# A change to a kernel

A Trainium2 kernel in Tile. Each change is traced through the code before it is run; then its result is given, and at the end why.

## The inputs

From the reference program:

~~~python
D_MODEL = 1024
BATCH = 1
SEQ = 2048
DEPTH = 1
N_META = 16
PAD = 128
BLOCK_Q = 128
EPS = 1e-6
NEG = -1e30
FOX_HEADS = 8
FOX_DH = 64
FOX_WIDTH = FOX_HEADS * FOX_DH
GLA_HEADS = 4
GLA_DK = 64
GLA_DV = 128
GLA_KW = GLA_HEADS * GLA_DK
GLA_WIDTH = GLA_HEADS * GLA_DV
GLA_RANK = 16
GLA_GATE_NORM = 16.0
GLA_CHUNK = 16
LRU_WIDTH = 2 * GLA_WIDTH
LRU_BLOCKS = 8
LRU_BS = LRU_WIDTH // LRU_BLOCKS
CONV_W = 4
LRU_C = 8.0
D_MIX = FOX_WIDTH + GLA_WIDTH + LRU_WIDTH
COL_SIZES = (FOX_WIDTH, FOX_WIDTH, FOX_WIDTH, FOX_HEADS, FOX_WIDTH,
             GLA_KW, GLA_KW, GLA_WIDTH, GLA_RANK, GLA_WIDTH,
             LRU_WIDTH, LRU_WIDTH)
D_IN = 3 * FOX_WIDTH + FOX_HEADS + FOX_WIDTH + 2 * GLA_KW + GLA_WIDTH + GLA_RANK + GLA_WIDTH + 2 * LRU_WIDTH
kernel_name = "hybrid_fox_gla_rglru_parallel_heads"
_first_inputs = setup_inputs
_narrow_inputs = setup_inputs
~~~

The reference program's inputs, by name, type and shape:

~~~text
x: float32 [1, 2048, 1024]
meta: float32 [16, 1024]
pre_g: float32 [1, 1024]
w_in: float32 [1, 1024, 5656]
b_f: float32 [1, 8]
w_a2: float32 [1, 16, 256]
b_a: float32 [1, 256]
gla_norm_g: float32 [1, 512]
conv_w: float32 [1, 4, 1024]
conv_b: float32 [1, 1024]
w_r: float32 [1, 8, 128, 128]
b_r: float32 [1, 1024]
w_i: float32 [1, 8, 128, 128]
b_i: float32 [1, 1024]
lru_lambda: float32 [1, 1024]
w_out: float32 [1, 2048, 1024]
post_g: float32 [1, 1024]
~~~

## The kernel

This version passes the check below.

~~~python
from contextlib import ExitStack
from itertools import chain
import numpy as np
import concourse.bass as bass
import concourse.tile as tile
from concourse import mybir
F32 = mybir.dt.float32
F32R = mybir.dt.float32r
BF16 = mybir.dt.bfloat16
F16 = mybir.dt.float16
I32 = mybir.dt.int32
U8 = mybir.dt.uint8
AF = mybir.ActivationFunctionType
ALU = mybir.AluOpType
AX = mybir.AxisListType
PSUM = bass.MemoryType.PSUM
DRAM = bass.MemoryType.DRAM
P = 128
D = 1024
KT = D // P
NM = 16
SEQ = 2048
T = NM + SEQ
CH = 512
NCH = SEQ // CH
NMIX = 2048
EPS = 1e-6
NEG = -1e30
FOX_Q, FOX_K, FOX_V, FOX_F, FOX_G = 0, 512, 1024, 1536, 1544
GLA_Q, GLA_K, GLA_V, GLA_A, GLA_G = 2056, 2312, 2568, 3080, 3096
LRU_X, LRU_G = 3608, 4632
NWB, RAWB = 6, 3
CHUNKS = [(0, NM)] + [(NM + CH * c, CH) for c in range(NCH)]
LEVELS = (64, 32, 16, 8, 4, 2, 1)
GROUPS = {}
_cols = []
def _add(name, start):
    GROUPS[name] = len(_cols)
    _cols.append(start)
for _p in range(2):
    _add(("gq", _p), GLA_Q + P * _p)
    _add(("gk", _p), GLA_K + P * _p)
    for _h in range(2):
        _add(("gv", _p, _h), GLA_V + 256 * _p + P * _h)
    for _h in range(2):
        _add(("gg", _p, _h), GLA_G + 256 * _p + P * _h)
for _p in range(4):
    _add(("fq", _p), FOX_Q + P * _p)
    _add(("fk", _p), FOX_K + P * _p)
    _add(("fv", _p), FOX_V + P * _p)
    _add(("fg", _p), FOX_G + P * _p)
for _p in range(8):
    _add(("lx", _p), LRU_X + P * _p)
    _add(("lg", _p), LRU_G + P * _p)
V_PREG, V_CONVB, V_BR, V_BI, V_LAM, V_CONVW = 0, 8, 16, 24, 32, 40
V_BA, V_GN, V_BF = 72, 74, 78
NVEC = 79
NCONST = 1408
FIRST = 3
FILL = (30, 23, 23, 22)
class Ctx:
    pass
LP = [(0, 272), (272, 448), (720, 448), (1168, 448), (1616, 448)]
OT = NMIX // P
BUFS = {"A0": 6, "A1": 6, "A2": 6, "A3": 6, "B0": 2, "B1": 2, "B2": 2, "B3": 2, "V": 6, "G": 2, "R": 1,
        "T": 4, "M": 1, "MV": 1, "YG": 2, "RS": 2, "ZS": 1, "ZA": 2, "PT": 8, "ED": 1, "Z": 1, "WH": 1, "WL": 1, "XC": 4, "X": 16, "L0": 4, "L1": 4, "L2": 2, "L3": 2, "L4": 6}
def unit(k, tag, shape, dt=F32, name=None):
    wide = tag in ("T", "Z", "WH", "WL")
    n = 1
    for d in shape[1:]:
        n *= d
    full = k.wk.tile([P, 2 * CH if wide else CH], dt, name=name or tag, tag=tag, bufs=BUFS[tag])
    ap = full[0:shape[0], 0:n]
    if len(shape) == 3:
        ap = ap.rearrange("p (a b) -> p a b", b=shape[2])
    return ap
PBUFS = {"pj": 2, "mx": 2, "st": 3, "pv": 1}
def bank(k, tag="pj"):
    return k.ps.tile([P, CH], F32, name=tag, bufs=PBUFS[tag])
def blocks(ps):
    return ps.rearrange("p (i t) -> p i t", t=P)
def carve(k, words):
    k.used += words
    assert k.used <= NCONST
    return k.const[:, k.used - words:k.used]
def small(k, name, shape, bufs=4, dt=F32):
    words = 1
    for d in shape[1:]:
        words *= d
    if name not in k.rings:
        k.rings[name] = [carve(k, words) for _ in range(bufs)]
    ring = k.rings[name]
    ring.append(ring.pop(0))
    ap = ring[-1][0:shape[0]].bitcast(dt)
    return ap.rearrange("p (a b) -> p a b", b=shape[2]) if len(shape) == 3 else ap
def drain(g):
    for _ in g:
        pass
def merge(main, fill, n_main, n_fill):
    done = 0
    for i in range(n_main):
        next(main, None)
        while done * n_main < (i + 1) * n_fill:
            next(fill, None)
            done += 1
    drain(main)
    drain(fill)
def hybrid_kernel(tc, xT, x, w_grp, w_fa, vecs, w_a2, w_r, w_i, w_out, post_g, masks, out, yD=None):
    nc = tc.nc
    with ExitStack() as es:
        k = Ctx()
        k.nc, k.tc = nc, tc
        k.ins = dict(xT=xT, x=x, w_grp=w_grp, w_fa=w_fa, vecs=vecs, w_a2=w_a2, w_r=w_r, w_i=w_i,
                     w_out=w_out, post_g=post_g, masks=masks, out=out)
        k.const = es.enter_context(tc.tile_pool(name="const", bufs=1)).tile([P, NCONST], F32, name="consts")
        k.used, k.rings = 0, {}
        k.ps = es.enter_context(tc.tile_pool(name="ps", bufs=1, space=PSUM))
        k.dram = es.enter_context(tc.tile_pool(name="dram", bufs=1, space=DRAM))
        k.yD = yD if yD is not None else k.dram.tile([NMIX, SEQ], F32, name="yD")
        k.cD = k.dram.tile([2, 8, T], F32, name="cD")
        k.rowD = k.dram.tile([6 * NCH, 2, 2, CH], F32, name="rowD")
        k.zD = k.dram.tile([8, T], F32, name="zD")
        k.laD = k.dram.tile([2, P, T], F32, name="laD")
        k.xp = es.enter_context(tc.tile_pool(name="xhat", bufs=1))
        k.wp = es.enter_context(tc.tile_pool(name="wts", bufs=2))
        k.wk = es.enter_context(tc.tile_pool(name="work", bufs=1))
        k.w = {}
        k.st = {}
        k.begun, k.todo, k.wbegun, k.ybegun = [], [], [], []
        setup_constants(k)
        norm = normalise(k)
        next(norm)
        next(norm)
        jobs = []
        order = [(t, c) for c in range(len(LP)) for t in range(3)]
        order += [(t, c) for t in range(3, 8) for c in range(len(LP))]
        load = {(0, 4): [("lx", 3), ("lg", 3)], (3, 0): [("lx", 4), ("lg", 4)]}
        for t in range(4, 7):
            load[t, 0] = [("lx", t + 1), ("lg", t + 1)]
        load[6, 0] = load[6, 0] + ["fa"]
        load[7, 0] = [("gk", 0), ("gv", 0, 0), ("gv", 0, 1)]
        load[7, 4] = [("gq", 0), ("gg", 0, 0), ("gg", 0, 1)]
        fa = {(6, 2): 0, (6, 4): 1, (7, 0): 2, (7, 1): 3, (7, 2): 4}
        for j, (t, c) in enumerate(order):
            flush = t == 2 if t < 3 else (j - 14) % 2 == 0
            jobs.append((load.get((t, c), []), lru_project(k, t, c), lru_mix(k, t, c, flush or j == 39), 4, 6))
            if (t, c) in fa:
                f = fa[t, c]
                jobs.append(([], fa_project(k, f), fa_mix(k, f), 4, 6))
        gla0, sums = len(jobs), forget_sums(k)
        for hp in range(2):
            for c in range(-1, NCH):
                load = {(0, 2): [("gk", 1), ("gv", 1, 0), ("gv", 1, 1), ("gq", 1), ("gg", 1, 0), ("gg", 1, 1)],
                        (1, 2): [("fk", 0), ("fv", 0), ("fq", 0), ("fg", 0)]}
                jobs.append((load.get((hp, c), []), gla_project(k, hp, c),
                             gla_mix(k, hp, c) if c >= 0 else gla_meta(k, hp), 8 if c >= 0 else 1, 24 if c >= 0 else 10))
        for p in range(4):
            for c in range(NCH):
                load = {}
                if p < 3:
                    load = {1: [("fk", p + 1), ("fv", p + 1)], 3: [("fq", p + 1), ("fg", p + 1)]}
                jobs.append((load.get(c, []), fox_prepare(k, p, c), fox_attend(k, p, c), 4 * c + 5,
                             FILL[c]))
        drain(jobs[0][1])
        for i, (_, _, mix, n_main, _) in enumerate(jobs):
            if i + 1 < len(jobs):
                _, prep, _, _, n_fill = jobs[i + 1]
            else:
                prep, n_fill = out_begin(k), 10
            k.todo += jobs[i][0]
            if i != gla0:
                post(k, 0 if len(k.todo) >= 4 else 2)
            if i % 3 != 1:
                next(norm, None)
            if i == 12:
                load_consts(k)
            if gla0 < i <= gla0 + 2:
                next(sums, None)
            if i >= len(jobs) - 2:
                y_end(k)
                y_begin(k, i - len(jobs) + 2)
            merge(mix, prep, n_main, n_fill)
        project_out(k)
def setup_constants(k):
    nc = k.nc
    k.vec = carve(k, NVEC)
    nc.sync.dma_start(out=k.vec, in_=k.ins["vecs"])
    k.ident = carve(k, P)
    k.identb = carve(k, P // 2).bitcast(BF16)
    k.trib = carve(k, P // 2).bitcast(BF16)
    k.triq = carve(k, P // 2).bitcast(BF16)
    k.ones = carve(k, P)
    nc.vector.memset(k.ones, 1.0)
    k.eps = carve(k, 1)
    nc.vector.memset(k.eps, EPS)
    tmp = unit(k, "R", [P, P], name="tmp")
    nc.gpsimd.affine_select(out=k.ident, in_=k.ones, pattern=[[-1, P]], base=0, channel_multiplier=1,
                            compare_op=ALU.is_equal, fill=0.0)
    nc.vector.tensor_copy(k.identb, k.ident)
    nc.vector.memset(tmp, 0.0)
    nc.gpsimd.affine_select(out=k.trib, in_=tmp, pattern=[[1, P]], base=0, channel_multiplier=-1,
                            compare_op=ALU.is_ge, fill=NEG)
    nc.gpsimd.affine_select(out=k.triq, in_=tmp, pattern=[[-1, P]], base=0, channel_multiplier=1,
                            compare_op=ALU.is_ge, fill=NEG)
    lam = k.vec[:, V_LAM:V_LAM + 8]
    t1 = carve(k, 8)
    k.ca = carve(k, 8)
    k.nca = carve(k, 8)
    nc.scalar.activation(t1, lam, AF.Abs)
    nc.scalar.activation(t1, t1, AF.Exp, scale=-1.0)
    nc.scalar.activation(t1, t1, AF.Ln, bias=1.0)
    nc.vector.tensor_scalar(out=k.ca, in0=lam, scalar1=-1.0, scalar2=0.0, op0=ALU.mult, op1=ALU.max)
    nc.vector.tensor_tensor(k.ca, k.ca, t1, op=ALU.add)
    nc.vector.tensor_single_scalar(k.nca, k.ca, 4.0, op=ALU.mult)
    nc.vector.tensor_single_scalar(k.ca, k.ca, -4.0, op=ALU.mult)
    k.hb = carve(k, 16)
    nc.vector.tensor_single_scalar(k.hb, k.vec[:, V_BR:V_BR + 16], 0.5, op=ALU.mult)
def load_consts(k):
    nc = k.nc
    k.masks = carve(k, (len(LEVELS) - 2) * P // 4).bitcast(U8).rearrange("p (l t) -> p l t", t=P)
    mf = unit(k, "T", [P, len(LEVELS), P], name="mf")
    nc.sync.dma_start(out=mf, in_=k.ins["masks"])
    nc.gpsimd.tensor_copy(k.masks, mf[:, 2:, :])
    k.mask0 = carve(k, P)
    nc.gpsimd.tensor_tensor(k.mask0, mf[:, 0, :], mf[:, 1, :], op=ALU.add)
    nc.gpsimd.tensor_tensor(k.mask0, k.mask0, k.ident, op=ALU.add)
def pow2_scale(k, sq, scale, inv, mul=None):
    nc = k.nc
    n = sq.shape[1]
    b = small(k, "p2b", [P, n], dt=I32)
    nc.vector.tensor_single_scalar(b, sq.bitcast(I32), 0x7F800000, op=ALU.bitwise_and)
    nc.vector.tensor_scalar(out=b, in0=b, scalar1=-0.5, scalar2=float(205 << 23), op0=ALU.mult, op1=ALU.add)
    si = scale.bitcast(I32)
    nc.vector.tensor_single_scalar(si, b, 0x7F800000, op=ALU.bitwise_and)
    nc.vector.tensor_scalar(out=inv.bitcast(I32), in0=si, scalar1=-1.0, scalar2=float(254 << 23),
                            op0=ALU.mult, op1=ALU.add)
    if mul is not None:
        nc.vector.tensor_scalar(out=inv, in0=inv, scalar1=mul, scalar2=None, op0=ALU.mult)
def normalise(k):
    nc = k.nc
    k.xh = k.xp.tile([P, KT, T], F16, name="xh")
    k.xl = k.xp.tile([P, KT, T], F16, name="xl")
    g = k.vec[:, V_PREG:V_PREG + 8]
    g2 = small(k, "g2", [P, 8], bufs=1)
    gm = small(k, "gm", [P, 2], bufs=1)
    nc.vector.tensor_tensor(g2, g, g, op=ALU.mult)
    nc.vector.tensor_reduce(gm[:, 0:1], g2, axis=AX.X, op=ALU.max)
    gp = bank(k, "mx")
    nc.tensor.transpose(out=gp[0:1, 0:P], in_=gm[:, 0:1], identity=k.ident)
    gr = small(k, "gr", [1, 2], bufs=1)
    nc.vector.tensor_reduce(gr[:, 0:1], gp[0:1, 0:P], axis=AX.X, op=ALU.max)
    nc.vector.tensor_single_scalar(gr[:, 0:1], gr[:, 0:1], 1024.0, op=ALU.mult)
    gb = bank(k, "mx")
    nc.tensor.matmul(out=gb[:, 0:1], lhsT=k.ones[0:1, :], rhs=gr[:, 0:1], start=True, stop=True)
    sx = small(k, "sx", [P, 1], bufs=1)
    k.isx = carve(k, 1)
    pow2_scale(k, gb[:, 0:1], sx, k.isx)
    gs = small(k, "gs", [P, 8], bufs=1)
    nc.vector.tensor_scalar(out=gs, in0=g, scalar1=sx, scalar2=None, op0=ALU.mult)
    for c, (u0, n) in enumerate(LP):
        u = slice(u0, u0 + n)
        xr = [unit(k, "X", [P, n], name="xr") for kt in range(KT)]
        sq = []
        for kt in range(KT):
            nc.sync.dma_start(out=xr[kt], in_=k.ins["xT"][:, kt, u])
        if c == 0:
            for nm in (("lx", 0), ("lg", 0), ("lx", 1), ("lg", 1), ("lx", 2), ("lg", 2)):
                load_begin(k, nm)
        for kt in range(KT):
            if kt % 2 == 0:
                sq.append(unit(k, "T", [P, 2, n], name="sq"))
            nc.scalar.activation(sq[-1][:, kt % 2, :], xr[kt], AF.Square)
        eng = nc.vector if c == 0 else nc.gpsimd
        eng.tensor_tensor(sq[0], sq[0], sq[1], op=ALU.add)
        eng.tensor_tensor(sq[2], sq[2], sq[3], op=ALU.add)
        nc.vector.tensor_tensor(sq[0], sq[0], sq[2], op=ALU.add)
        nc.vector.tensor_tensor(sq[0][:, 0, :], sq[0][:, 0, :], sq[0][:, 1, :], op=ALU.add)
        if c:
            yield
        ps = bank(k, "mx")
        nc.tensor.matmul(out=ps[:, 0:n], lhsT=k.ones, rhs=sq[0][:, 0, :], start=True, stop=True)
        rs = unit(k, "R", [P, n], name="rs")
        nc.scalar.activation(rs, ps[:, 0:n], AF.Sqrt, scale=1.0 / D, bias=k.eps)
        nc.vector.reciprocal(rs, rs)
        if c == 0:
            load_end(k)
            load_end(k)
        for kt in range(KT):
            nc.vector.scalar_tensor_tensor(out=xr[kt], in0=xr[kt], scalar=gs[:, kt:kt + 1], in1=rs,
                                           op0=ALU.mult, op1=ALU.mult)
            nc.scalar.copy(out=k.xh[:, kt, u], in_=xr[kt])
            eng = nc.gpsimd if kt % 2 else nc.vector
            eng.tensor_tensor(k.xl[:, kt, u], xr[kt], k.xh[:, kt, u], op=ALU.subtract)
        if c == 0:
            load_end(k)
            load_end(k)
        yield
def load_begin(k, nm):
    nc = k.nc
    cols, src = (48, k.ins["w_fa"]) if nm == "fa" else (P, k.ins["w_grp"][GROUPS[nm]])
    raw = k.wp.tile([P, KT, P], F32, name="raw", bufs=RAWB)[:, :, 0:cols]
    nc.sync.dma_start(out=raw, in_=src)
    whl = k.wp.tile([P, 2, KT, P], F16, name="whl", bufs=NWB)
    wh, wl = whl[:, 0, :, 0:cols], whl[:, 1, :, 0:cols]
    k.begun.append((nm, raw, wh, wl, squares(k, [(raw, wl)])))
def load_end(k):
    nc = k.nc
    nm, raw, wh, wl, ss = k.begun.pop(0)
    sc, inv = scale_of(k, ss, mul=k.isx)
    hinv = small(k, "hinv", [P, 1], bufs=8)
    nc.vector.tensor_single_scalar(hinv, inv, 0.5, op=ALU.mult)
    nc.scalar.activation(wh, raw, AF.Copy, scale=sc)
    nc.vector.scalar_tensor_tensor(out=wl, in0=raw, scalar=sc, in1=wh, op0=ALU.mult, op1=ALU.subtract)
    k.w[nm] = wh, wl, inv, hinv
def post(k, n=1):
    while k.begun:
        load_end(k)
    for _ in range(min(n, len(k.todo))):
        load_begin(k, k.todo.pop(0))
def squares(k, tiles):
    ss = small(k, "ss", [P, 2], bufs=6)[:, 0:len(tiles)]
    for i, (raw, junk) in enumerate(tiles):
        k.nc.scalar.activation(junk.bitcast(BF16), raw, AF.Square, accum_out=ss[:, i:i + 1])
    return ss
def scale_of(k, ss, mul=None):
    nc = k.nc
    n = ss.shape[1]
    ps = bank(k, "mx")
    for i in range(n):
        nc.tensor.matmul(out=ps[:, 0:1], lhsT=k.ones, rhs=ss[:, i:i + 1], start=i == 0, stop=i == n - 1)
    sc = small(k, "sc", [P, 1])
    inv = small(k, "inv", [P, 1], bufs=20)
    pow2_scale(k, ps[:, 0:1], sc, inv, mul=mul)
    return sc, inv
def proj_cm(k, ps, w, u0, n, m=P):
    nc = k.nc
    i = 0
    for kt in range(KT):
        for a, b in ((w[0], k.xh), (w[0], k.xl), (w[1], k.xh)):
            nc.tensor.matmul(out=ps, lhsT=a[:, kt, 0:m], rhs=b[:, kt, u0:u0 + n], start=i == 0, stop=i == 23)
            i += 1
            if i in (8, 16):
                yield
def proj_tm(k, ps, w, u0, m):
    nc = k.nc
    i = 0
    for kt in range(KT):
        for a, b in ((k.xh, w[0]), (k.xh, w[1]), (k.xl, w[0])):
            nc.tensor.matmul(out=ps, lhsT=a[:, kt, u0:u0 + m], rhs=b[:, kt, :], start=i == 0, stop=i == 23)
            i += 1
def rows_spread(k, i, ps):
    nc = k.nc
    D = k.rowD[i]
    zs = unit(k, "ZS", [P, CH], name="zs")
    nc.scalar.copy(out=zs, in_=ps)
    for h in range(2):
        nc.sync.dma_start(out=D[0, h:h + 1, :], in_=zs[64 * h:64 * h + 1, :])
    zt = small(k, "zt", [P, 8], bufs=2)
    nc.sync.dma_start(out=zt, in_=D[0].rearrange("h (q e) -> (h q) e", e=8))
    return D, zt
def rows_back(k, D, zt):
    k.nc.sync.dma_start(out=D[1].rearrange("h (q e) -> (h q) e", e=8), in_=zt)
def silu_gate(k, ps, hinv, out):
    nc = k.nc
    nc.scalar.activation(out, ps, AF.Tanh, scale=hinv)
    nc.vector.scalar_tensor_tensor(out=out, in0=out, scalar=1.0, in1=ps, op0=ALU.add, op1=ALU.mult)
def lru_project(k, t, c):
    nc = k.nc
    wx, wg = k.w["lx", t], k.w["lg", t]
    st = k.st
    u0, n = LP[c]
    if c == 0 and t % 4 == 0:
        wri = unit(k, "Z", [P, 8, P], name="wri")
        for i in range(4):
            nc.sync.dma_start(out=wri[:, 2 * i, :], in_=k.ins["w_r"][t + i])
            nc.sync.dma_start(out=wri[:, 2 * i + 1, :], in_=k.ins["w_i"][t + i])
        hi = unit(k, "WH", [P, 8, P], dt=F32R, name="wrih")
        lo = unit(k, "WL", [P, 8, P], dt=F32R, name="wril")
        nc.scalar.copy(out=hi, in_=wri)
        nc.vector.tensor_tensor(lo, wri, hi.bitcast(F32), op=ALU.subtract)
        st["wri"] = hi, lo
    if c == 0:
        st["w", t] = [w[:, 2 * (t % 4):2 * (t % 4) + 2, :] for w in st["wri"]]
    ps = bank(k)
    yield from proj_cm(k, ps[:, 0:n], wx, u0, n)
    lx = unit(k, "B0", [P, 3 + n], name="lx")
    if c == 0:
        nc.gpsimd.memset(lx[:, 0:3], 0.0)
    else:
        nc.gpsimd.tensor_copy(lx[:, 0:3], st["lx", t])
    nc.scalar.activation(lx[:, 3:3 + n], ps[:, 0:n], AF.Copy, scale=wx[2])
    if c + 1 < len(LP):
        st["lx", t] = small(k, "lxc", [P, 3])
        nc.gpsimd.tensor_copy(st["lx", t], lx[:, n:n + 3])
    cw = lambda j: k.vec[:, V_CONVW + 8 * j + t:V_CONVW + 8 * j + t + 1]
    xc = unit(k, "L0", [P, n], name="xc")
    nc.vector.tensor_scalar(out=xc, in0=lx[:, 3:3 + n], scalar1=cw(3), scalar2=k.vec[:, V_CONVB + t:V_CONVB + t + 1],
                            op0=ALU.mult, op1=ALU.add)
    for j in range(3):
        nc.vector.scalar_tensor_tensor(out=xc, in0=lx[:, j:j + n], scalar=cw(j), in1=xc, op0=ALU.mult, op1=ALU.add)
    xch, xcl = (unit(k, "XC", [P, n], dt=F32R, name="xcs") for _ in range(2))
    nc.scalar.copy(out=xch, in_=xc)
    nc.gpsimd.tensor_tensor(xcl, xc, xch.bitcast(F32), op=ALU.subtract)
    yield
    ps = bank(k)
    yield from proj_cm(k, ps[:, 0:n], wg, u0, n)
    st["job"] = st.get("job", 0) + 1
    gate = unit(k, f"B{1 + st['job'] % 3}", [P, n], name="gate")
    silu_gate(k, ps[:, 0:n], wg[3], gate)
    st["c", t, c] = xc, xch, xcl, gate
    yield
def lru_mix(k, t, c, flush):
    nc = k.nc
    st = k.st
    u0, n = LP[c]
    xc, xch, xcl, gate = st.pop(("c", t, c))
    ca, nca = k.ca[:, t:t + 1], k.nca[:, t:t + 1]
    yield
    g = []
    for gi in range(2):
        pg = bank(k, "st")
        wh, wl = (w[:, gi, :] for w in st["w", t])
        for i, (a, b) in enumerate(((wh, xch), (wl, xch), (wh, xcl))):
            nc.tensor.matmul(out=pg[:, 0:n], lhsT=a, rhs=b, start=i == 0, stop=i == 2)
        x = unit(k, f"L{1 + gi}", [P, n], name="gt")
        nc.scalar.activation(x, pg[:, 0:n], AF.Tanh, scale=0.5, bias=k.hb[:, 8 * gi + t:8 * gi + t + 1])
        g.append(x)
    yield
    a, v = (unit(k, "L4", [P, n], name=nm) for nm in ("a", "v"))
    nc.scalar.activation(a, g[0], AF.Exp, scale=ca, bias=ca)
    nc.scalar.activation(g[0], g[0], AF.Tanh, scale=nca, bias=nca)
    nc.gpsimd.tensor_tensor(v, a, a, op=ALU.mult)
    nc.vector.scalar_tensor_tensor(out=v, in0=v, scalar=1.0, in1=g[0], op0=ALU.add, op1=ALU.mult)
    nc.vector.scalar_tensor_tensor(out=xc, in0=g[1], scalar=1.0, in1=xc, op0=ALU.add, op1=ALU.mult)
    yield
    st.setdefault("lru", []).append((t, c, a, v, xc, g[0], gate))
    if not flush:
        return
    jobs = st.pop("lru")
    for _, _, _, v, _, _, _ in jobs:
        nc.scalar.activation(v, v, AF.Sqrt, scale=0.25)
    for t, c, a, v, xc, h, gate in jobs:
        u0, n = LP[c]
        nc.gpsimd.tensor_tensor(v, v, xc, op=ALU.mult)
        nc.vector.tensor_tensor_scan(h, a, v, 0.0 if c == 0 else st["h", t], op0=ALU.mult, op1=ALU.add)
        if c + 1 < len(LP):
            st["h", t] = small(k, "hc", [P, 1])
            nc.vector.tensor_copy(st["h", t], h[:, n - 1:n])
        y = unit(k, "L3", [P, n], name="yl")
        nc.vector.scalar_tensor_tensor(out=y, in0=h, scalar=k.w["lg", t][3], in1=gate, op0=ALU.mult, op1=ALU.mult)
        a0 = max(u0, NM)
        nc.sync.dma_start(out=k.yD[1024 + P * t:1024 + P * t + P, a0 - NM:u0 + n - NM], in_=y[:, a0 - u0:n])
    yield
def fa_project(k, c):
    u0, n = CHUNKS[c]
    ps = bank(k)
    yield from proj_cm(k, ps[0:48, 0:n], k.w["fa"], u0, n, m=48)
    nc, w = k.nc, k.w["fa"]
    ga = unit(k, "A3", [48, n], name="ga")
    nc.vector.tensor_scalar(out=ga[32:48, :], in0=ps[32:48, 0:n], scalar1=w[2][32:48], scalar2=None, op0=ALU.mult)
    zf = unit(k, "A3", [8, n], name="zf")
    nc.scalar.activation(zf, ps[0:8, 0:n], AF.Identity, scale=w[2][0:8], bias=k.vec[0:8, V_BF:V_BF + 1])
    nc.sync.dma_start(out=k.zD[:, u0:u0 + n], in_=zf)
    k.st["fa", c] = ga
    yield
def fa_mix(k, c):
    nc = k.nc
    u0, n = CHUNKS[c]
    ga = k.st.pop(("fa", c))
    wa2 = unit(k, "A2", [48, 256], name="wa2")
    nc.sync.dma_start(out=wa2[32:48, :], in_=k.ins["w_a2"])
    yield
    z = unit(k, "T", [P, 2, n], name="z")
    for hp in range(2):
        pz = bank(k, "st")
        nc.tensor.matmul(out=pz[:, 0:n], lhsT=wa2[32:48, P * hp:P * hp + P], rhs=ga[32:48, :], start=True, stop=True)
        nc.scalar.activation(z[:, hp, :], pz[:, 0:n], AF.Identity, bias=k.vec[:, V_BA + hp:V_BA + hp + 1])
    yield
    log_sigmoid(k, z, unit(k, "T", [P, 2, n], name="e"))
    nc.sync.dma_start(out=k.laD[:, :, u0:u0 + n].rearrange("h p n -> p h n"), in_=z)
    yield
def log_sigmoid(k, z, e):
    nc = k.nc
    nc.scalar.activation(e, z, AF.Abs)
    nc.scalar.activation(e, e, AF.Exp, scale=-1.0)
    nc.scalar.activation(e, e, AF.Ln, bias=1.0)
    nc.vector.scalar_tensor_tensor(out=z, in0=z, scalar=0.0, in1=e, op0=ALU.min, op1=ALU.subtract)
def forget_sums(k):
    nc = k.nc
    nb = P // 8
    bl = T // nb
    z, e, cs = (unit(k, "A0", [P, bl], name="zc") for _ in range(3))
    nc.sync.dma_start(out=z, in_=k.zD.rearrange("h (i t) -> (h i) t", t=bl))
    log_sigmoid(k, z, e)
    nc.vector.tensor_tensor_scan(cs, k.ones[:, 0:1].to_broadcast([P, bl]), z, 0.0, op0=ALU.mult, op1=ALU.add)
    before = unit(k, "G", [P, P], name="before")
    nc.gpsimd.affine_select(out=before, in_=k.ones, pattern=[[1, P]], base=0, channel_multiplier=-1,
                            compare_op=ALU.is_gt, fill=0.0)
    nc.gpsimd.affine_select(out=before, in_=before, pattern=[[-nb, 8], [0, nb]], base=0, channel_multiplier=1,
                            compare_op=ALU.is_ge, fill=0.0)
    yield
    ps = bank(k, "mx")
    nc.tensor.matmul(out=ps[:, 0:1], lhsT=before, rhs=cs[:, bl - 1:bl], start=True, stop=True)
    off = small(k, "off", [P, 1], bufs=1)
    nc.vector.tensor_copy(off, ps[:, 0:1])
    nc.vector.tensor_scalar(out=cs, in0=cs, scalar1=off, scalar2=-8.0, op0=ALU.add, op1=ALU.mult)
    hi = unit(k, "G", [P, bl], dt=F32R, name="chi")
    lo = unit(k, "R", [P, bl], dt=F32R, name="clo")
    nc.vector.tensor_copy(hi, cs)
    nc.vector.tensor_tensor(lo, cs, hi.bitcast(F32), op=ALU.subtract)
    for i, part in enumerate((hi, lo)):
        nc.sync.dma_start(out=k.cD[i].rearrange("h (i t) -> (h i) t", t=bl), in_=part.bitcast(F32))
def gla_project(k, hp, c):
    nc = k.nc
    meta = c < 0
    u0, n = CHUNKS[c + 1]
    nb, bl = (1, NM) if meta else (4, P)
    w = [k.w[nm] for nm in (("gk", hp), ("gv", hp, 0), ("gv", hp, 1))]
    last = lambda: post(k) if c >= 0 else None
    d = {}
    k.st["g", hp, c] = d
    la = unit(k, "V", [P, n], name="la")
    nc.sync.dma_start(out=la, in_=k.laD[hp, :, u0:u0 + n])
    b = unit(k, "G", [P, n], name="b")
    for i in range(nb):
        s = slice(i * bl, (i + 1) * bl)
        nc.vector.tensor_tensor_scan(b[:, s], k.ones[:, 0:bl], la[:, s], 0.0, op0=ALU.mult, op1=ALU.add)
    ps = bank(k)
    yield from proj_cm(k, ps[:, 0:n], w[0], u0, n)
    last()
    ks = unit(k, "B0", [P, n], name="ks")
    nc.vector.tensor_scalar(out=ks, in0=ps[:, 0:n], scalar1=w[0][2], scalar2=None, op0=ALU.mult)
    yield
    bv = b.rearrange("p (i t) -> p i t", t=bl)
    ed = unit(k, "ED", [P, n], name="ed")
    nc.gpsimd.tensor_tensor(ed.rearrange("p (i t) -> p i t", t=bl), bv[:, :, bl - 1:bl].to_broadcast([P, nb, bl]), bv,
                            op=ALU.subtract)
    nc.scalar.activation(ed, ed, AF.Exp, scale=1.0 / 16.0)
    nc.gpsimd.tensor_tensor(ed, ks, ed, op=ALU.mult)
    V = []
    for h in range(2):
        ps = blocks(bank(k))
        for i in range(nb):
            proj_tm(k, ps[0:bl, i, :], w[1 + h], u0 + i * bl, bl)
            yield
        last()
        v = unit(k, "A2", [P, 4, P], name="gv")
        nc.scalar.activation(v[0:bl, 0:nb, :], ps[0:bl, 0:nb, :], AF.Copy, scale=w[1 + h][2][0:bl])
        V.append(v)
    tp = blocks(bank(k, "mx"))
    for i in range(nb):
        nc.tensor.transpose(out=tp[0:bl, i, :], in_=ed[:, i * bl:(i + 1) * bl], identity=k.ident)
    kT = unit(k, "R", [P, 4, P], name="kT")
    nc.scalar.copy(out=kT[0:bl, 0:nb, :], in_=tp[0:bl, 0:nb, :])
    d.update(b=b, ks=ks, V=V, kT=kT)
    if meta:
        return
    wq = k.w["gq", hp]
    ps = bank(k)
    yield from proj_cm(k, ps, wq, u0, n)
    last()
    qs = unit(k, "B1", [P, n], name="qs")
    nc.vector.tensor_scalar(out=qs, in0=ps, scalar1=wq[2], scalar2=0.125, op0=ALU.mult, op1=ALU.mult)
    eb = unit(k, "B3", [P, n], name="eb")
    nc.scalar.activation(eb, b, AF.Exp, scale=1.0 / 16.0)
    qd = unit(k, "B2", [P, n], name="qd")
    nc.gpsimd.tensor_tensor(qd, qs, eb, op=ALU.mult)
    yield
    gate = []
    for h in range(2):
        wg = k.w["gg", hp, h]
        ps = bank(k)
        yield from proj_cm(k, ps, wg, u0, n)
        last()
        g = unit(k, "A3", [P, n], name="gate")
        silu_gate(k, ps, wg[3], g)
        gate.append(g)
        yield
    d.update(qs=qs, eb=eb, qd=qd, gate=gate)
def gla_update(k, d, nb, bl):
    nc = k.nc
    up = blocks(bank(k, "mx"))
    for i in range(nb):
        for h in range(2):
            hs = slice(64 * h, 64 * h + 64)
            nc.tensor.matmul(out=up[hs, i, :], lhsT=d["kT"][0:bl, i, hs], rhs=d["V"][h][0:bl, i, :],
                             start=True, stop=True)
    return up
def gla_meta(k, hp):
    d = k.st.pop(("g", hp, -1))
    up = gla_update(k, d, 1, NM)
    S = unit(k, "V", [P, 4, P], name="S")
    k.nc.vector.tensor_copy(S[:, 0, :], up[:, 0, :])
    k.st["S"] = S
    yield
def gla_mix(k, hp, c):
    nc = k.nc
    d = k.st.pop(("g", hp, c))
    b, ks, qs, V, gate, qd, eb = (d[x] for x in ("b", "ks", "qs", "V", "gate", "qd", "eb"))
    up = gla_update(k, d, 4, P)
    S = k.st["S"]
    nS = unit(k, "V", [P, 4, P], name="S")
    for i in range(4):
        nc.vector.scalar_tensor_tensor(out=S[:, i + 1, :] if i < 3 else nS[:, 0, :], in0=S[:, i, :],
                                       scalar=eb[:, i * P + P - 1:i * P + P], in1=up[:, i, :],
                                       op0=ALU.mult, op1=ALU.add)
    k.st["S"] = nS
    at = [unit(k, "A1", [P, 4, P], name="at") for _ in range(2)]
    v4 = lambda ap, C: ap.rearrange("p (i two t) -> p i two t", two=2, t=C)
    def level(C):
        x = unit(k, "A0", [P, CH], name="lv")
        xv, b4 = v4(x, C), v4(b, C)
        r = b4[:, :, 0, C - 1:C].to_broadcast([P, CH // (2 * C), C])
        nc.gpsimd.tensor_tensor(xv[:, :, 0, :], r, b4[:, :, 0, :], op=ALU.subtract)
        nc.gpsimd.tensor_tensor(xv[:, :, 1, :], b4[:, :, 1, :], r, op=ALU.subtract)
        nc.scalar.activation(x, x, AF.Exp, scale=1.0 / 16.0)
        nc.vector.tensor_tensor(xv[:, :, 0, :], xv[:, :, 0, :], v4(ks, C)[:, :, 0, :], op=ALU.mult)
        nc.vector.tensor_tensor(xv[:, :, 1, :], xv[:, :, 1, :], v4(qs, C)[:, :, 1, :], op=ALU.mult)
        return x
    for li, C in enumerate((0,) + LEVELS[2:]):
        if C:
            xk = xq = level(C)
        else:
            xk, xq = ks, qs
            wide = [(W, level(W)) for W in LEVELS[:2]]
        sps = [blocks(bank(k, "st")) for _ in range(2)]
        for h in range(2):
            for i in range(4):
                hs, s = slice(64 * h, 64 * h + 64), slice(i * P, i * P + P)
                nc.tensor.matmul(out=sps[h][:, i, :], lhsT=xk[hs, s], rhs=xq[hs, s], start=True, stop=True)
        if not C:
            yield
        for h in range(2):
            hs = slice(64 * h, 64 * h + 64)
            if C:
                nc.vector.copy_predicated(at[h], k.masks[:, li - 1:li, :].to_broadcast([P, 4, P]), sps[h])
                continue
            for W, x in wide:
                for i in range(4):
                    for s0 in range(0, P, 2 * W):
                        nc.tensor.matmul(out=sps[h][s0:s0 + W, i, s0 + W:s0 + 2 * W],
                                         lhsT=x[hs, i * P + s0:i * P + s0 + W],
                                         rhs=x[hs, i * P + s0 + W:i * P + s0 + 2 * W], start=True, stop=True)
            nc.vector.tensor_tensor(at[h], sps[h], k.mask0.unsqueeze(1).to_broadcast([P, 4, P]), op=ALU.mult)
        yield
    y = [unit(k, "YG", [P, CH], name="yg") for _ in range(2)]
    gn = small(k, "gn", [P, 2])
    ss = bank(k, "mx")
    for h in range(2):
        hs, hd = slice(64 * h, 64 * h + 64), 2 * hp + h
        o = bank(k, "pv")
        for i in range(4):
            s = slice(i * P, i * P + P)
            nc.tensor.matmul(out=o[:, s], lhsT=V[h][:, i, :], rhs=at[h][:, i, :], start=True, stop=False)
            nc.tensor.matmul(out=o[:, s], lhsT=S[hs, i, :], rhs=qd[hs, s], start=False, stop=True)
        sq = unit(k, "V", [P, CH], name="sq")
        nc.scalar.activation(sq, o, AF.Square)
        nc.vector.tensor_tensor(gn[:, h:h + 1], k.vec[:, V_GN + hd:V_GN + hd + 1], k.w["gg", hp, h][3], op=ALU.mult)
        nc.vector.scalar_tensor_tensor(out=y[h], in0=o, scalar=gn[:, h:h + 1], in1=gate[h],
                                       op0=ALU.mult, op1=ALU.mult)
        nc.tensor.matmul(out=ss[hs, :], lhsT=k.ones[:, 0:64], rhs=sq, start=True, stop=True)
    D, zt = rows_spread(k, 4 * NCH + NCH * hp + c, ss)
    nc.scalar.activation(zt, zt, AF.Sqrt, scale=1.0 / P, bias=k.eps)
    nc.vector.reciprocal(zt, zt)
    rows_back(k, D, zt)
    for h in range(2):
        hd = 2 * hp + h
        rs = unit(k, "RS", [P, CH], name="rs")
        nc.sync.dma_start(out=rs, in_=D[1, h:h + 1, :].to_broadcast([P, CH]))
        nc.gpsimd.tensor_tensor(y[h], y[h], rs, op=ALU.mult)
        nc.sync.dma_start(out=k.yD[512 + P * hd:512 + P * hd + P, CH * c:CH * c + CH], in_=y[h])
    yield
def split_pair(k, ps, n, inv, A, B, q):
    nc = k.nc
    for h in range(2):
        src = slice(64 * h, 64 * h + 64)
        hi, lo = (slice(64, P), slice(0, 64)) if q else (slice(0, 64), slice(64, P))
        nc.scalar.activation(A[h][0:64, :], ps[src, 0:n], AF.Copy, scale=inv[src])
        nc.scalar.activation(B[h][hi, :], ps[src, 0:n], AF.Copy, scale=inv[src])
        nc.vector.scalar_tensor_tensor(out=B[h][lo, :], in0=ps[src, 0:n], scalar=inv[src],
                                       in1=A[h][0:64, :].bitcast(F32), op0=ALU.mult, op1=ALU.subtract)
def fox_keys(k, p, c):
    nc = k.nc
    wk = k.w["fk", p]
    u0, n = CH * c, (CH if c < NCH else NM)
    if c < NCH:
        KA = [unit(k, f"A{h}", [68, n], dt=F32R, name="KA") for h in range(2)]
        KB = [unit(k, f"A{2 + h}", [P, n], dt=F32R, name="KB") for h in range(2)]
    else:
        last = unit(k, "M", [P, CH], dt=F32R, name="last")
        KA = [last[0:68, NM * h:NM * h + NM] for h in range(2)]
        KB = [last[:, NM * h + 2 * NM:NM * h + 3 * NM] for h in range(2)]
    for h in range(2):
        nc.gpsimd.memset(KA[h][64:68, :].bitcast(F32), 1.0)
        nc.sync.dma_start(out=KA[h][64:66, :].bitcast(F32), in_=k.cD[:, 2 * p + h, u0:u0 + n])
    ps = bank(k)
    yield from proj_cm(k, ps[:, 0:n], wk, u0, n)
    split_pair(k, ps, n, wk[2], KA, KB, 0)
    k.st["k", p, c] = [KA, KB]
    yield
def fox_values(k, p, c):
    nc = k.nc
    wv = k.w["fv", p]
    m, nb = (P, 4) if c < NCH else (NM, 1)
    V = unit(k, "V" if c < NCH else "MV", [m, nb, P], name="fv")
    ps = blocks(bank(k))
    for i in range(nb):
        proj_tm(k, ps[0:m, i, :], wv, CH * c + P * i, m)
        yield
    nc.scalar.activation(V[0:m, :, :], ps[0:m, 0:nb, :], AF.Copy, scale=wv[2][0:m])
    k.st["k", p, c].append(V)
def fox_gate(k, p, c):
    wg = k.w["fg", p]
    ps = bank(k)
    yield from proj_cm(k, ps, wg, NM + CH * c, CH)
    gate = unit(k, "G", [P, CH], name="gate")
    silu_gate(k, ps, wg[3], gate)
    k.st["gate", p, c] = gate
    yield
def fox_prepare(k, p, c):
    nc, st = k.nc, k.st
    if c == 0:
        yield from fox_keys(k, p, 0)
    yield from fox_keys(k, p, c + 1)
    if c == 0:
        post(k)
    wq = k.w["fq", p]
    u0 = NM + CH * c
    QA = [unit(k, f"B{h}", [68, CH], dt=F32R, name="QA") for h in range(2)]
    QB = [unit(k, f"B{2 + h}", [P, CH], dt=F32R, name="QB") for h in range(2)]
    for h in range(2):
        nc.gpsimd.memset(QA[h][64:68, :].bitcast(F32), 1.0)
    ps = bank(k)
    yield from proj_cm(k, ps, wq, u0, CH)
    split_pair(k, ps, CH, wq[2], QA, QB, 1)
    yield
    rest = chain(*([fox_values(k, p, 0)] if c == 0 else []), fox_values(k, p, c + 1), fox_gate(k, p, c))
    mp = small(k, "mp", [P, 8, 5], bufs=2)
    nc.vector.memset(mp, -3e38)
    for i in range(4):
        for h in range(2):
            for pc in range(c + 2 if i == 3 else c + 1):
                KA = st["k", p, pc][0][h]
                n = NM if pc > c else CH if pc < c else min(CH, NM + P * (i + 1))
                d0, d1, off = (P - NM, P, 0) if pc > c else (0, min(P, CH - NM - P * i), NM + P * i)
                wd = n if pc > c else max(n, 192)
                ps = bank(k, "mx")
                nc.tensor.matmul(out=ps[:, 0:wd], lhsT=QA[h][0:66, P * i:P * i + P], rhs=KA[0:66, 0:wd],
                                 start=True, stop=pc < c)
                if pc >= c:
                    nc.tensor.matmul(out=ps[:, off:off + d1 - d0], lhsT=k.identb, rhs=k.triq[:, d0:d1],
                                     start=False, stop=True)
                nc.vector.tensor_reduce(mp[:, 4 * h + i, pc:pc + 1], ps[:, 0:n], axis=AX.X, op=ALU.max)
            yield
            if next(rest, 0) is None:
                yield
    mm = small(k, "mm", [P, 8], bufs=2)
    nc.vector.tensor_reduce(mm, mp, axis=AX.X, op=ALU.max)
    for _ in range(1):
        if next(rest, 0) is None:
            yield
    ps = bank(k, "mx")
    nc.tensor.transpose(out=ps[0:8, 0:P], in_=mm, identity=k.ident)
    dr = small(k, "dr", [8, 2, P], bufs=1, dt=F32R)
    nc.scalar.activation(dr[:, 0, :], ps[0:8, 0:P], AF.Copy, scale=-1.0)
    nc.vector.scalar_tensor_tensor(out=dr[:, 1, :], in0=ps[0:8, 0:P], scalar=-1.0,
                                   in1=dr[:, 0, :].bitcast(F32), op0=ALU.mult, op1=ALU.subtract)
    for h in range(2):
        for t in range(2):
            nc.sync.dma_start(out=QA[h][66 + t:67 + t, :].bitcast(F32).rearrange("o (i q) -> o i q", q=P),
                              in_=dr[4 * h:4 * h + 4, t, :].bitcast(F32))
    yield from rest
    st["q", p, c] = QA, QB
def fox_attend(k, p, c):
    nc, st = k.nc, k.st
    QA, QB = st.pop(("q", p, c))
    gate = st.pop(("gate", p, c))
    pv = bank(k, "pv")
    za = [unit(k, "ZA", [P, CH], name="za") for _ in range(2)]
    nj = 4 * c + 5
    todo = []
    for j in range(nj):
        KA, KB, V = st["k", p, j // 4]
        d = j - 4 * c
        off = 0 if d <= 0 else P * d - NM
        m = NM if d == 4 else P
        o2 = min(off, CH - 192) if m == P else off
        pt = [unit(k, "PT", [P, CH], name="pt") for _ in range(2)]
        kk = slice(P * (j % 4), P * (j % 4) + m)
        for h in range(2):
            sp = bank(k, "st")
            nc.tensor.matmul(out=sp[0:m, o2:], lhsT=KA[h][:, kk], rhs=QA[h][:, o2:], start=True, stop=False)
            nc.tensor.matmul(out=sp[0:m, o2:], lhsT=KB[h][:, kk], rhs=QB[h][:, o2:], start=False, stop=d < 0)
            if d >= 0:
                v0 = NM if d == 0 else 0
                v1 = NM if d == 4 else P
                nc.tensor.matmul(out=sp[0:m, off:off + v1 - v0], lhsT=k.identb[0:m, 0:m],
                                 rhs=k.trib[0:m, v0:v1], start=False, stop=True)
            nc.scalar.activation(pt[h][0:m, off:], sp[0:m, off:], AF.Exp, scale=0.125)
            if j == 1:
                if off:
                    nc.vector.tensor_copy(za[h][:, 0:off], p0[h][:, 0:off])
                nc.vector.tensor_tensor(za[h][:, off:], p0[h][:, off:], pt[h][:, off:], op=ALU.add)
            elif j > 1:
                nc.vector.tensor_tensor(za[h][0:m, off:], za[h][0:m, off:], pt[h][0:m, off:], op=ALU.add)
        if j == 0:
            p0 = pt
        todo.append((j, m, off, pt, V))
        if len(todo) == 3 or j == nj - 1:
            for j1, m1, off1, pt1, V1 in todo[:2] if j < nj - 1 else todo:
                for h in range(2):
                    hs = slice(64 * h, 64 * h + 64)
                    nc.tensor.matmul(out=pv[hs, off1:], lhsT=V1[0:m1, j1 % 4, hs], rhs=pt1[h][0:m1, off1:],
                                     start=j1 == 0, stop=j1 == nj - 1)
            todo = todo[2:]
        yield
    o = unit(k, "R", [P, CH], name="fo")
    nc.scalar.copy(out=o, in_=pv)
    nc.gpsimd.tensor_tensor(o, o, gate, op=ALU.mult)
    zp = bank(k, "mx")
    for h in range(2):
        hs = slice(64 * h, 64 * h + 64)
        nc.tensor.matmul(out=zp[hs, :], lhsT=k.ones[:, 0:64], rhs=za[h], start=True, stop=True)
    D, zt = rows_spread(k, NCH * p + c, zp)
    nc.vector.reciprocal(zt, zt)
    nc.vector.tensor_scalar(out=zt, in0=zt, scalar1=k.w["fg", p][3], scalar2=None, op0=ALU.mult)
    rows_back(k, D, zt)
    rz = unit(k, "RS", [P, CH], name="rz")
    for h in range(2):
        nc.sync.dma_start(out=rz[64 * h:64 * h + 64, :], in_=D[1, h:h + 1, :].to_broadcast([64, CH]))
    nc.gpsimd.tensor_tensor(o, o, rz, op=ALU.mult)
    nc.sync.dma_start(out=k.yD[P * p:P * p + P, CH * c:CH * c + CH], in_=o)
def out_begin(k):
    nc = k.nc
    v = lambda t: t.rearrange("p k t -> p (k t)")[:, 0:OT * D].rearrange("p (k n) -> p k n", n=D)
    k.WH, k.WL = v(k.xh), v(k.xl)
    k.winv = [unit(k, f"B{h}", [P, CH], name="winv") for h in range(2)]
    k.pg = [unit(k, f"B{2 + h}", [P, CH], name="pg") for h in range(2)]
    for h in range(2):
        nc.sync.dma_start(out=k.pg[h], in_=k.ins["post_g"][:, CH * h:CH * h + CH].to_broadcast([P, CH]))
    wout_begin(k, 0)
    yield
    for g in range(1, 6):
        wout_begin(k, g)
        if g == 2:
            y_end(k)
            y_begin(k, 2)
        if g == 4:
            y_end(k)
        yield
        if g < 5:
            wout_end(k)
            yield
def wout_begin(k, g):
    nc = k.nc
    tiles = []
    for q in range(2):
        raw = k.wp.tile([P, KT, P], F32, name="raw", bufs=RAWB)
        nc.sync.dma_start(out=raw, in_=k.ins["w_out"][g, q])
        tiles.append((raw, k.WL[:, KT * q:KT * q + KT, P * g:P * g + P]))
    k.wbegun.append((g, tiles, squares(k, tiles)))
def wout_end(k):
    nc = k.nc
    g, tiles, ss = k.wbegun.pop(0)
    sc, inv = scale_of(k, ss)
    n = slice(P * g, P * g + P)
    for q, (raw, lo) in enumerate(tiles):
        hi = k.WH[:, KT * q:KT * q + KT, n]
        nc.scalar.activation(hi, raw, AF.Copy, scale=sc)
        nc.vector.scalar_tensor_tensor(out=lo, in0=raw, scalar=sc, in1=hi, op0=ALU.mult, op1=ALU.subtract)
    wi = k.winv[g // 4][:, P * (g % 4):P * (g % 4) + P]
    nc.gpsimd.tensor_scalar(out=wi, in0=k.ones, scalar1=inv, scalar2=None, op0=ALU.mult)
def y_begin(k, t):
    nc = k.nc
    if t >= SEQ // P:
        return
    s = slice(P * t, P * t + P)
    yv = k.yD.rearrange("(h t p) n -> h p t n", p=P, h=2)
    tiles = []
    for h in range(2):
        raw = k.wp.tile([P, KT, P], F32, name="raw", bufs=RAWB)
        nc.sync.dma_start(out=raw, in_=yv[h, :, :, s])
        yhl = k.wp.tile([P, 2, KT, P], F16, name="whl", bufs=NWB)
        tiles.append((raw, yhl[:, 1], yhl[:, 0]))
    k.ybegun.append((t, tiles, squares(k, [x[0:2] for x in tiles])))
def y_end(k):
    nc = k.nc
    if not k.ybegun:
        return
    t, tiles, ss = k.ybegun.pop(0)
    s = slice(P * t, P * t + P)
    sc, inv = scale_of(k, ss)
    for raw, yl, yh in tiles:
        nc.scalar.activation(yh, raw, AF.Copy, scale=sc)
        nc.vector.scalar_tensor_tensor(out=yl, in0=raw, scalar=sc, in1=yh, op0=ALU.mult, op1=ALU.subtract)
    xt = [unit(k, "A0", [P, CH], name="xt") for h in range(2)]
    for h in range(2):
        nc.sync.dma_start(out=xt[h], in_=k.ins["x"][s, CH * h:CH * h + CH])
    k.st["y", t] = [x[2] for x in tiles], [x[1] for x in tiles], inv, xt
def project_out(k):
    NT = SEQ // P
    work = [(t, q, q + 2) for q in range(0, 8, 2) for t in range(FIRST)]
    work += [(t, h, h + 4) for t in range(FIRST, NT) for h in (0, 4)]
    tiles = {}
    for i, (t, g0, g1) in enumerate(work):
        if t not in tiles:
            tiles[t] = dict(ss=small(k, "sso", [P, 4]), n=0, o=[unit(k, "A1", [P, CH], name="o") for _ in range(2)])
        out_part(k, t, g0, g1, tiles[t])
        if i in (0, 1, 3, 4):
            wout_end(k)
            if i < 3:
                wout_begin(k, 6 + i)
        if g1 == 8:
            y_end(k)
        if g1 == 8:
            out_finish(k, t, tiles.pop(t))
            y_begin(k, t + FIRST)
def out_part(k, t, g0, g1, d):
    nc = k.nc
    yh, yl, inv, xt = k.st["y", t]
    ns, nh = slice(P * g0, P * g1), g0 // 4
    cs = slice(P * (g0 % 4), P * (g0 % 4) + P * (g1 - g0))
    po = bank(k, ("pj", "st")[nh])[:, cs]
    i = 0
    for kt in range(OT):
        h, kk = kt // KT, kt % KT
        for a, b in ((yh, k.WH), (yh, k.WL), (yl, k.WH)):
            nc.tensor.matmul(out=po, lhsT=a[h][:, kk, :], rhs=b[:, kt, ns], start=i == 0, stop=i == 3 * OT - 1)
            i += 1
    o = d["o"][nh][:, cs]
    nc.vector.scalar_tensor_tensor(out=o, in0=po, scalar=inv, in1=k.winv[nh][:, cs], op0=ALU.mult, op1=ALU.mult)
    sq = unit(k, "A2", [P, P * (g1 - g0)], dt=BF16, name="sqo")
    nc.scalar.activation(sq, o, AF.Square, accum_out=d["ss"][:, d["n"]:d["n"] + 1])
    d["n"] += 1
def out_finish(k, t, d):
    nc = k.nc
    xt = k.st.pop(("y", t))[3]
    s = slice(P * t, P * t + P)
    o = d["o"]
    rs = small(k, "rso", [P, 1])
    nc.vector.tensor_reduce(rs, d["ss"][:, 0:d["n"]], axis=AX.X, op=ALU.add)
    nc.scalar.activation(rs, rs, AF.Sqrt, scale=1.0 / D, bias=k.eps)
    nc.vector.reciprocal(rs, rs)
    for nh in range(2):
        ns = slice(CH * nh, CH * nh + CH)
        nc.vector.scalar_tensor_tensor(out=o[nh], in0=o[nh], scalar=rs, in1=k.pg[nh], op0=ALU.mult, op1=ALU.mult)
        nc.gpsimd.tensor_tensor(o[nh], o[nh], xt[nh], op=ALU.add)
        nc.sync.dma_start(out=k.ins["out"][s, ns], in_=o[nh])
def layout(x, meta, pre_g, w_in, b_f, w_a2, b_a, gla_norm_g, conv_w, conv_b, w_r, b_r, w_i, b_i,
           lru_lambda, w_out, post_g):
    f = lambda a: np.asarray(a)
    x2 = f(x)[0]
    xT = np.concatenate([f(meta).T, x2.T], axis=1).reshape(KT, P, T).transpose(1, 0, 2)
    w = f(w_in)[0]
    grp = np.stack([w[:, c:c + P].reshape(KT, P, P).transpose(1, 0, 2) for c in _cols])
    fa = np.zeros((D, 48), w.dtype)
    fa[:, 0:8] = w[:, FOX_F:FOX_F + 8]
    fa[:, 32:48] = w[:, GLA_A:GLA_A + 16]
    fa = fa.reshape(KT, P, 48).transpose(1, 0, 2)
    vecs = np.zeros((P, NVEC), w.dtype)
    for off, a in ((V_PREG, pre_g), (V_CONVB, conv_b), (V_BR, b_r), (V_BI, b_i), (V_LAM, lru_lambda)):
        vecs[:, off:off + 8] = f(a)[0].reshape(8, P).T
    vecs[:, V_CONVW:V_CONVW + 32] = f(conv_w)[0].reshape(4 * 8, P).T
    vecs[:, V_BA:V_BA + 2] = f(b_a)[0].reshape(2, P).T
    vecs[:, V_GN:V_GN + 4] = f(gla_norm_g)[0].reshape(4, P).T
    vecs[0:8, V_BF] = f(b_f)[0]
    s, t = np.arange(P)[:, None], np.arange(P)[None, :]
    masks = np.stack([(s // (2 * C) == t // (2 * C)) & (s // C % 2 == 0) & (t // C % 2 == 1) for C in LEVELS],
                     axis=1).astype(np.float32)
    wo = f(w_out)[0].reshape(2, KT, P, KT, P).transpose(3, 0, 2, 1, 4)
    return dict(xT=xT, x=x2, w_grp=grp, w_fa=fa, vecs=vecs, w_a2=f(w_a2)[0], w_r=f(w_r)[0], w_i=f(w_i)[0],
                w_out=wo, post_g=f(post_g), masks=masks)
def kernel(**inputs):
    import concourse.bacc as _bacc
    import concourse.tile as _tile
    from concourse.bass_utils import run_bass_kernel_spmd as _run
    nc = _bacc.Bacc("TRN2", target_bir_lowering=False, num_devices=1)
    arrays, args = {}, []
    for name, a in layout(**inputs).items():
        a = np.ascontiguousarray(a)
        arrays[f"in_{name}_dram"] = a
        args.append(nc.dram_tensor(f"in_{name}_dram", a.shape, mybir.dt.from_np(a.dtype), kind="ExternalInput").ap())
    args.append(nc.dram_tensor("out_0_dram", (SEQ, D), F32, kind="ExternalOutput").ap())
    with _tile.TileContext(nc, auto_bufs=True) as tc:
        hybrid_kernel(tc, *args)
    r = _run(nc, [arrays], core_ids=[0])
    return r.results[0]["out_0_dram"].reshape(1, SEQ, D)
~~~

## The check

Each version is built for the chip and then run in the instruction-level simulator with its race detector on. The run must end, and the outputs must be finite and agree with the reference within bounds. A version can fail by a data race, a semaphore race, a deadlock, NaN or inf, wrong values, a read of memory that it has not written, or a refusal by the build. The simulator fills memory that was never written with NaN and refuses most reads of bytes that still belong to an earlier tile. Tile gives a tile its slot at its first write; tiles of one tag take their slots in the order in which the code first writes them, while other ready work may be reordered; a deadlock over slots is found when the kernel is built.

## Change 1, to the kernel above

~~~diff
--- before.py
+++ after.py
@@ -627,7 +627,12 @@
         for h in range(2):
             for i in range(4):
                 hs, s = slice(64 * h, 64 * h + 64), slice(i * P, i * P + P)
-                nc.tensor.matmul(out=sps[h][:, i, :], lhsT=xk[hs, s], rhs=xq[hs, s], start=True, stop=True)
+                if C:
+                    for g in range(0, P, 32):
+                        e = slice(i * P + g, i * P + g + 32)
+                        nc.tensor.matmul(out=sps[h][g:g + 32, i, g:g + 32], lhsT=xk[hs, e], rhs=xq[hs, e], start=True, stop=True)
+                else:
+                    nc.tensor.matmul(out=sps[h][:, i, :], lhsT=xk[hs, s], rhs=xq[hs, s], start=True, stop=True)
         if not C:
             yield
         for h in range(2):
~~~

### Trace

1. The diff has one hunk, in the score loop of `gla_mix`. For `C != 0`, the single matmul per `(h, i)` that filled `sps[h][:, i, :]` (128 partitions by 128 columns) becomes four matmuls, g = 0, 32, 64, 96. They write `sps[h][g:g + 32, i, g:g + 32]` from `xk[hs, e]` and `xq[hs, e]`. For `C == 0` the old matmul stays. The PSUM tag is "st" with 3 buffers. No shape, tag or allocation changes.

2. Which levels are affected: the loop runs over `(0,) + LEVELS[2:]`, so C = 0, 16, 8, 4, 2, 1. Five of the six trips take the new branch. The `wide` levels 64 and 32 belong to the trip C = 0, which keeps the full write before its own overlays.

3. Are 32-wide diagonal blocks enough arithmetic? A mask for C is true where s and t share a group of 2C, with s in its first half and t in its second. For C = 16 the group is 32, so s = 0..15 meets t = 16..31; the last group is s = 96..111, t = 112..127. For C = 1 the groups are pairs. All true positions lie in the 32 by 32 diagonal blocks at 0, 32, 64, 96, so no needed score is lost.

4. Are the new operands legal? For h = 1, i = 3, g = 96: `e` = 480..511 and `hs` = 64..127, so lhsT is [64, 32], rhs is [64, 32], and the output is partitions 96..127, columns 96..127 of block 3. Output columns within the bank are 480..511, and 512 fp32 make one bank. The Trainium skill's tensor engine page allows column tiles starting at 0/32/64/96, and the row start is 0 or 64. Dtypes are unchanged F32. Nothing here is out of form.

5. Can `start=True` on one small matmul damage another? The PSUM page says it clears written bits for the bank and the quadrants written, not data. Each block is one complete matmul with start and stop, and nothing accumulates on it later. Could row tiles collide? h = 0 writes `sps[0]` and h = 1 writes `sps[1]`, two live tiles in different banks, so one bank gets only one row tile in this trip. This closes on the two separate `bank(k, "st")` calls.

6. Who reads `sps[h]` afterwards? The line is `nc.vector.copy_predicated(at[h], k.masks[:, li - 1:li, :].to_broadcast([P, 4, P]), sps[h])`. Its data operand is the whole tile: 128 partitions, 4 blocks, 128 columns, hence 512 words per partition. Take partition 0 at C = 16: the new writes give it columns 0..31 of each block, 128 words in all. Columns 32..127 of each block, 384 words, are read but not written. A middle partition, 64, holds only columns 64..95; partition 127 holds only 96..127. Three quarters of the operand has no writer under this tile.

7. Does something else write those bytes under the same tile? `sps = [blocks(bank(k, "st")) for _ in range(2)]` runs inside the loop, so each trip takes new tiles. For C = 16 they are fresh allocations following the two of C = 0, rotating over three slots. With the third slot free or last used by earlier `lru_mix`, `fa_mix` or GLA tiles, and the other from C = 0, the bytes outside the diagonal belong to an earlier tile or were never written. No memset covers them, and the `wide` loop is skipped by `continue` when C is nonzero.

8. Does the predicate excuse the read? The mask decides which elements of `at[h]` are replaced; it does not narrow the access pattern of the source, which still names all 512 words. The Trainium skill does not say that masked source elements go unfetched. The stated simulator refuses most reads of bytes still owned by an earlier tile, and it acts on the access rather than the selected result. If such a read were let through, the false mask would discard the stale data and the values would be right, by step 3.

9. Ordering: tensor writes to `sps[h]` and the vector read are tied by Tile's dependencies on the tile, and the matmuls precede the read in the code. Slot counts do not change: three "st" buffers with two live per trip, as for the same calls before. No cycle or race arises from more matmuls on the same tiles.

10. Forecast: the arithmetic, tile positions and banks hold. The fault met first is in `gla_mix(k, 0, 0)` at C = 16, h = 0, where `copy_predicated` reads whole `sps[0]` although only its diagonal blocks were written. The rest belongs to an earlier tile or was never written, on every schedule. The remaining doubt is whether the check covers masked-out source elements.

Verdict before the run: it reads memory that it has not written, or goes out of bounds (chance of passing: 8 in 100).

### Result

The version read memory that it had not written, or went out of bounds.

~~~text
RuntimeError: Attempt to read data for psum tensor st_5282 (id: 223) accessed memory that's potentially conflicting with
  - mx_4995 (line 79, 
~~~

## Trying a fix

Steps 6 to 8 found this fault: `st_5282` (id 223) is likely one `sps` tile, read whole by `copy_predicated`. The bytes likely still belong to `mx_4995`, an "mx" bank rather than the earlier "st" tile step 7 expected. The message is cut after line 79.

~~~diff
--- before.py
+++ after.py
@@ -639,5 +639,8 @@
             hs = slice(64 * h, 64 * h + 64)
             if C:
-                nc.vector.copy_predicated(at[h], k.masks[:, li - 1:li, :].to_broadcast([P, 4, P]), sps[h])
+                for g in range(0, P, 32):
+                    e = slice(g, g + 32)
+                    nc.vector.copy_predicated(at[h][e, :, e], k.masks[e, li - 1:li, e].to_broadcast([32, 4, 32]),
+                                              sps[h][e, :, e])
                 continue
             for W, x in wide:
~~~

Each read now covers 32 partitions and the same 32 columns of four blocks, exactly what the small matmuls write. Masks at C = 16 or less are false elsewhere, so `at[h]` keeps its values there. Output, mask and source start in the same quadrant. Vector instructions for these copies grow fourfold, while slots and space stay equal. The small remaining risk is the sliced three-dimensional predicate operand or a later fault hidden by this stop. Chance of passing: 90 in 100.

The patched version passed the check.

The run confirms that the check passes once the predicated copies read just the written diagonal blocks; the patched version was not run on a chip. The patch cures the fault by removing the unwritten reads, and every small matmul of the change stays. It gives up the single copy per level and `h`, which becomes four instructions. The `C == 0` branch still writes its whole tile before the full read, so nothing there needs mending.

## Why change 1 failed

The rule comes from the stated check: most reads may not touch bytes that still belong to an earlier tile, and, as the run shows, the whole access pattern of the source counts here, not the elements that a mask selects. In the passing kernel the full `sps[h][:, i, :]` matmuls wrote all 512 words per partition before the copy read them.

On a chip (not run) the values should be right, given that a predicated copy leaves unselected elements alone: the masks for `C` up to 16 are true only inside the 32 by 32 diagonal blocks, so stale words would be fetched and not selected. On that premise only the checker objects.

The trace in hindsight. The forecast of a failure was right; step 6 decided it, and step 7 found no other writer in the new tile.

Step 7 is false where it has the leftover bytes come from "rotating over three slots", if that means "st" tiles: the message, as far as it is printed, gives an "mx" tile as the earlier owner. How a bank passed between tags is not shown; `auto_bufs=True` is a possible reason.

The result settles the doubt that step 10 leaves open, as step 8 expected: the mask does not excuse the read, and the patched version passes with the reads narrowed. The location in step 10, `gla_mix(k, 0, 0)` at C = 16 and `h` = 0, was a guess that the message neither confirms nor refutes.

To carry over. When a change narrows the writes to a fresh tile, compare each later read's full access pattern with the written region; a predicate on the read does not narrow what this checker counts as read.
